# A change to a kernel

A Trainium2 kernel in raw Bass. Each change is traced through the code before it is run; then its result is given, and at the end why.

## The inputs

From the reference program:

~~~python
D_MODEL = 1024
BATCH = 1
SEQ = 1024
DEPTH = 2
N_META = 16
HEAD_DIM = 64
RWKV_HEADS = 8
RWKV_WIDTH = RWKV_HEADS * HEAD_DIM
DECAY_LORA = 64
ICLR_LORA = 64
GATE_LORA = 160
GN_EPS = 64e-5
MLA_HEADS = 8
QK_NOPE_DIM = 64
QK_ROPE_DIM = 32
V_HEAD_DIM = 64
Q_LORA_RANK = 256
KV_LORA_RANK = 256
ROPE_THETA = 10000.0
ATTN_BLOCK = 128
MLA_WIDTH = MLA_HEADS * V_HEAD_DIM
D_FF = 2816
CONV_WIDTH = 3
N_BRANCHES = 2
RWKV_COLS = 3 * RWKV_WIDTH + DECAY_LORA + ICLR_LORA + GATE_LORA
MLA_COLS = Q_LORA_RANK + KV_LORA_RANK + QK_ROPE_DIM
GATE_COLS = N_BRANCHES * D_MODEL
IN_COLS = RWKV_COLS + MLA_COLS + GATE_COLS
DEEPNORM_ALPHA = float((2 * DEPTH) ** 0.25)
DEEPNORM_BETA = float((8 * DEPTH) ** -0.25)
LN_EPS = 1e-5
RMS_EPS = 1e-6
kernel_name = "hybrid_rwkv7_mla_convffn_deepnorm"
~~~

The reference program's inputs, by name, type and shape:

~~~text
x: float32 [1, 1024, 1024]
meta_tokens: float32 [16, 1024]
ln_in_g: float32 [1024]
ln_in_b: float32 [1024]
w_in: float32 [2, 1024, 4416]
mu_shift: float32 [2, 1824]
w0: float32 [2, 512]
w_lora_up: float32 [2, 64, 512]
a0: float32 [2, 512]
a_lora_up: float32 [2, 64, 512]
g_lora_up: float32 [2, 160, 512]
k_k: float32 [2, 512]
k_a: float32 [2, 512]
r_k: float32 [2, 8, 64]
lnx_g: float32 [2, 512]
lnx_b: float32 [2, 512]
q_norm_g: float32 [2, 256]
w_uq: float32 [2, 256, 768]
kv_norm_g: float32 [2, 256]
w_uk: float32 [2, 256, 512]
w_uv: float32 [2, 256, 512]
w_proj_rwkv: float32 [2, 512, 1024]
w_proj_mla: float32 [2, 512, 1024]
w_out: float32 [2, 1024, 1024]
ln1_g: float32 [2, 1024]
ln1_b: float32 [2, 1024]
w_up: float32 [2, 1024, 5632]
conv_w: float32 [2, 3, 5632]
conv_b: float32 [2, 5632]
w_down: float32 [2, 2816, 1024]
ln2_g: float32 [2, 1024]
ln2_b: float32 [2, 1024]
~~~

## The kernel

This version passes the check below. Parts that the changes do not touch are left out, as marked.

~~~python
import itertools
import math
from contextlib import ExitStack
import concourse.bass as bass
from concourse import mybir
F32 = mybir.dt.float32
F32R = mybir.dt.float32r
ACT = mybir.ActivationFunctionType
ALU = mybir.AluOpType
AX = mybir.AxisListType
P = 128
DM = 1024
SEQ = 1024
META = 16
T = SEQ + META
DEPTH = 2
KD = DM // P
NB = 3
NW = 348
TP = NB * NW
CH = 104
NC = T // CH
HEADS = 8
BLK = 128
# ... lines 25 to 32 left out
HD = 64
RW = HEADS * HD
RT = RW // P
DECAY_LORA, ICLR_LORA, GATE_LORA = 64, 64, 160
G1 = GATE_LORA - P
# ... lines 38 to 40 left out
NOPE, ROPE = 64, 32
# ... lines 42 to 46 left out
FT = FF // P
# ... lines 48 to 58 left out
SB = 26
NBL = CH // SB
# ... lines 61 to 69 left out
class Count:
    def __init__(self, sem, credit=0, step=1):
        self.sem, self.credit, self.step = sem, credit, step
    def of(self, n):
        return n * self.step + self.credit * self.step
    def give(self, eng):
        eng.sem_inc(self.sem, self.credit * self.step)
class Steps:
    def __init__(self, sem, names):
        self.sem, self.names, self.per, self.at = sem, list(names), len(names), 0
# ... lines 80 to 82 left out
    def did(self, ins, name):
        assert self.names[self.at] == name, (self.names[self.at], name)
        self.at = (self.at + 1) % self.per
        ins.then_inc(self.sem, 1)
    def of(self, i, name, back=0):
        value = i * self.per + (1 - back) * self.per + self.names.index(name) + 1
        assert not isinstance(value, int) or value > 0, (i, name, back)
        return value
class Phase:
    FIRST = 180
    LATE = 3
    def __init__(self, nc, *names):
        self.nc, self.names = nc, names
    def __enter__(self):
        self.stack = ExitStack()
        self.sems = [self.stack.enter_context(self.nc.semaphore(n, num=self.FIRST + i)) for i, n in enumerate(self.names)]
        self.block_cm = self.nc.Block()
        self.block = self.block_cm.__enter__()
        return self.block, self.sems
    def __exit__(self, *e):
        self.block_cm.__exit__(*e)
        nums = sorted(s.num for s in self.sems)
        assert nums == list(range(nums[0], nums[0] + len(nums)))
        self.nc.all_engine_barrier(sems_to_clear=range(nums[0], nums[-1] + 1))
        self.stack.close()
def build(nc, a, out):
    ds = bass.ds
    cursor = [0]
    def place(name, shape, dt, at):
        n = 4
        for s in shape[1:]:
            n *= s
        t = nc.alloc_sbuf_tensor_at(name, shape, dt, offset=at)
        cursor[0] = at + (n + 31) // 32 * 32
        return t
    def after(name, shape, dt=F32):
        return place(name, shape, dt, cursor[0])
    cursor[0] = 16512
# ... lines 121 to 124 left out
    w_raw = [after(f"w_raw{i}", [P, 1024]) for i in range(2)]
    w_hi, w_lo = [], []
# ... lines 127 to 138 left out
    base = cursor[0]
    EPS_LN, EPS_RMS, EPS_GN, LN_SCALE = (consts[:, i:i + 1] for i in range(4))
    psum = nc.alloc_psum_tensor("psum", [P, 8, 512], F32)
    pset = [psum[:, 0:NB, 0:NW], psum[:, NB:2 * NB, 0:NW]]
    def dram(name, shape):
        return nc.dram_tensor(name, shape, F32, kind="Internal").ap()
    q_d = dram("q_scratch", [HEADS, QK, TP])
    k_d = dram("k_scratch", [HEADS, QK, TP])
    v_d = dram("v_scratch", [NC, CH, RW])
# ... lines 148 to 153 stand in the diff
    f_d = dram("f_scratch", [FT, P, T])
    wsum_d = dram("wsum_scratch", [4, MF, P, KF, P])
    acc_d = dram("acc_scratch", [KD, P, TP])
    inv_d = dram("inverse_scratch", [2, NBL, NC, HEADS, SB, SB])
    V_MU, V_W0, V_A0, V_KK, V_KA, V_RK, V_LG, V_LB = 0, 15, 19, 23, 27, 31, 35, 39
    V_QN, V_KN, V_L1G, V_L1B, V_L2G, V_L2B, V_CW = 43, 45, 47, 55, 63, 71, 79
    def chunks3(ap):
        return ap.rearrange("p (b n) -> p b n", b=NB)
    def two(ap):
        return ap.rearrange("p (b n) -> p b n", b=2)
    def nrange(n):
        return slice(n * NW, (n + 1) * NW)
    def product(bank, kt, lhs_hi, lhs_lo, rhs_hi, rhs_lo, ready=None):
        last = None
# ... lines 168 to 190 left out
    def keep_warm(bank, n):
        for _ in range(n):
            nc.tensor.matmul(psum[0:CH, bank, 0:4 * CH], ident[0:CH, 0:CH], pair_mask[:, :], start=True, stop=True)
    def product32(bank, pairs):
        last = None
        for k, (w, x) in enumerate(pairs):
            for n in range(NB):
                last = nc.tensor.matmul(bank[:, n, :], w, x[:, nrange(n)], start=(k == 0),
                                        stop=(k == len(pairs) - 1))
        return last
# ... lines 201 to 204 left out
    def split_unit(pool, u, s, loads, loaded, hi_done, split, free, width=1024):
# ... lines 206 to 211 left out
    def split_next(pool, u, hi_done, lo_done, width=1024):
        nc.gpsimd.tensor_tensor(w_hi[u][:, 0:width], w_raw[u][:, 0:width], consts[:, 4:5].broadcast_to([P, width]), ALU.mult).then_inc(hi_done, 1)
        pool.wait_ge(hi_done, u + 1)
        nc.gpsimd.tensor_tensor(w_lo[u][:, 0:width], w_raw[u][:, 0:width], w_hi[u][:, 0:width], ALU.subtract).then_inc(lo_done, 1)
        pool.wait_ge(lo_done, u + 1)
    def stream(s5):
        loaded0, loaded1, hi_done, split, used = s5
# ... lines 219 to 230 left out
    def mixed_unit(l):
# ... lines 232 to 234 left out
        raw = w_raw[0][:, :].rearrange("p (k n) -> p k n", k=KD)
        return [(raw[:, :, c:c + n], w[:, :, at:at + n]) for c, n, at in mix]
    cursor[0] = base + 4 * (TP + 1) + 12
# ... lines 238 to 273 left out
    with Phase(nc, "const_loaded", "inv_loaded", "act_steps", "dve_steps", "pool_steps", "pe_tr", "pe_rows", "rows_loaded", "first0_in", "first1_in", "ident_in", "first_up", "diag_zero", "diag_in",
               *[f"tok{i}_loaded" for i in range(NC)]) as (block, sm):
        const_loaded, inv_loaded, act_s, dve_s, pool_s, pe_tr, pe_rows, rows_loaded = sm[0:8]
        first_in, ident_in, first_up = sm[8:10], sm[10], sm[11]
        diag_zero, diag_in = sm[12:14]
        tok_loaded = sm[14:]
        acts, dves, pools = Steps(act_s, act_names), Steps(dve_s, dve_names), Steps(pool_s, pool_names)
# ... lines 281 to 360 left out
        def _(act):
# ... lines 362 to 381 left out
            for g, chunks in enumerate(in_groups):
                c0, n = chunks[0], len(chunks)
                for k in range(KD):
# ... lines 385 to 388 left out
                    acts.did(nc.scalar.activation(hst[m % 4][:, 0:n * CH], psum[:, 6 + k % 2 if g else k, 0:n * CH], ACT.Identity,
                                                  bias=inv[:, KD + k:KD + k + 1], scale=inv[:, k:k + 1]), f"aff{g}_{k}")
# ... lines 391 to 452 left out
            pe.wait_ge(dves.sem, dves.of(0, "pad1"))
# ... lines 454 to 485 left out
    gate_landed = [landing("gate_landed", l, 2) for l in range(DEPTH)]
    def layer(l):
        w_in_v = a["w_in"][l].rearrange("(k p) n -> p k n", p=P)
        vecs = vecs_of[l]
        cursor[0] = base
        gd1 = after("gd1", [P, TP + 1])
        gd0_at = cursor[0]
        gd0 = after("gd0", [P, TP])
        lora_x = after("lora_x", [P, TP])
        rwkv_base = cursor[0]
# ... lines 496 to 523 left out
        cursor[0] = qn_at
# ... lines 525 to 531 left out
        cursor[0] = pair_at
# ... lines 533 to 543 left out
        cursor[0] = early_at
# ... lines 545 to 555 left out
        with Phase(nc, "raw0_loaded", "raw1_loaded", "hi_done", "split", "used", "act_steps", "dve_steps", "pe_tile",
# ... lines 557 to 560 left out
            hi_done, split, used = sm[2:5]
# ... lines 562 to 674 left out
                pe.wait_ge(acts.sem, acts.of(0, "sq0"))
# ... lines 676 to 689 left out
                        pe.wait_ge(acts.sem, acts.of(0, "gd1"))
# ... lines 691 to 831 left out
        cursor[0] = rwkv_base
# ... lines 833 to 837 left out
        cursor[0] = ident_at + 512
# ... lines 839 to 845 left out
        cursor[0] = raw1_at + 4 * row_bytes
# ... lines 847 to 898 left out
        pe_n, act_n, dve_n, pool_n = [], [], [], []
# ... lines 900 to 931 left out
        with Phase(nc, "pe_steps", "act_steps", "dve_steps", "pool_steps", "qk00_in", "qk01_in", "qk10_in", "qk11_in", "v0_in", "v1_in", "y0_out",
                   "next_in", "next_hi", "next_lo", "pads", "next_tile") as (block, sm):
            pes, acts, dves, pools = Steps(sm[0], pe_n), Steps(sm[1], act_n), Steps(sm[2], dve_n), Steps(sm[3], pool_n)
            qk_in, v_in, y_out = (sm[4:6], sm[6:8]), sm[8:10], (sm[10], y_landed[l])
            next_in, next_hi, next_lo, pads, next_tile = sm[11:16]
# ... lines 937 to 940 left out
            def row_taken(m):
                g, b, e, part = row_order[m]
# ... lines 943 to 960 left out
            def _(sp):
# ... lines 962 to 969 left out
                def load_values(g):
                    if g >= 2:
                        sp.wait_ge(pes.sem, pes.of(0, f"O{PS * (g - 1) - 1}"))
                    cols = slice(g * P, (g + 1) * P)
# ... lines 974 to 997 left out
            def _(pool):
# ... lines 999 to 1003 left out
                def add(n):
# ... lines 1005 to 1020 left out
                    else:
                        part = acc_[0:kb, :, off:off + w]
# ... lines 1023 to 1026 left out
                for n in range(NS):
# ... lines 1028 to 1030 left out
                    if quarter_at(n):
                        u, q = quarter_at(n)
                        cols = slice(256 * q, 256 * q + 256)
# ... lines 1034 to 1042 left out
            def _(pe):
# ... lines 1044 to 1071 left out
                def scores(n, e):
# ... lines 1073 to 1082 left out
                    keys, cols = slice(c * BLK, c * BLK + kb), slice(q0, q0 + w)
# ... lines 1084 to 1139 left out
            def _(act):
# ... lines 1141 to 1160 left out
                for n in range(NS):
# ... lines 1162 to 1168 left out
                    if s in HALF_AT and g + 1 < RT:
# ... lines 1170 to 1173 left out
                        for h in range(2):
                            cols = slice(h * TP // 2, (h + 1) * TP // 2)
# ... lines 1176 to 1178 left out
            def _(dve):
# ... lines 1180 to 1193 left out
                def low(g, x, e):
                    p = g % 2
                    lo, raw, hi = (k_lo, k_raw, k_hi) if x == "k" else (q_lo, q_raw, q_hi)
                    if g:
                        dve.wait_ge(acts.sem, acts.of(0, f"hi{g}_{x}{e}_1"))
                    dves.did(nc.vector.tensor_tensor(lo[p][e][:, :], raw[p][e][:, :], hi[p][e][0:QK, :], ALU.subtract), f"lo{g}_{x}{e}")
# ... lines 1200 to 1219 left out
        cursor[0] = rwkv_base
# ... lines 1221 to 1223 left out
        diff = [after(f"diff{i}", [P, TP]) for i in range(2)]
        mu = [after(f"mu{i}", [P, 1]) for i in range(2)]
# ... lines 1226 to 1252 stand in the diff
            outs = [Count(o, 1, 16) for o in (sm[9], rkv_landed[l])]
            next_in = sm[10]
# ... lines 1255 to 1260 stand in the diff
            def _(sp):
                def wsum_load(k):
# ... lines 1263 to 1273 left out
                for u in range(nt):
# ... lines 1275 to 1277 left out
                    elif u >= 2:
                        wsum_store(u - 2)
                        if u < KF:
# ... lines 1281 to 1288 stand in the diff
                    sp.dma_start(rkv[:, n, :], rkv_d[n * RT]).then_inc(next_in, 16)
                for s in range(2):
                    sp.wait_ge(split.sem, split.of(nt + s + 1))
                    sp.dma_start(kview(KD)(w_raw[s]), w_in_v[:, :, GATE0 + s * P:GATE0 + (s + 1) * P]).then_inc(first_in[s], 16)
                sp.wait_ge(first_in[1], 16)
                for b in range(2):
                    sp.wait_ge(wsum_out[b], 16 * ((KF + 1 - b) // 2))
                sp.wait_ge(next_in, 16 * 4)
            @block.gpsimd
            def _(pool):
# ... lines 1299 to 1309 left out
                used.give(pool)
                sums.give(pool)
                pool.sem_inc(hi_done.sem, 2)
                for u in range(nt):
# ... lines 1314 to 1322 stand in the diff
                    pe.wait_ge(split.sem, split.of(u + 1))
                    product(pset[s], KD, wtile(w_hi[s], KD), wtile(w_lo[s], KD), hk(h_hi), hk(h_lo)).then_inc(used.sem, 1)
                pe.sem_inc(used.sem, 1)
                tile(1, 1)
                with pe.Fori(0, nt // 2) as i:
                    for s in range(2):
# ... lines 1329 to 1341 stand in the diff
                apre.give(act)
# ... lines 1343 to 1348 stand in the diff
                    apre.did(nc.scalar.activation(chunks3(raw_p[s][:, 1:TP + 1]), pset[s], ACT.Copy), ("raw_a", "raw_b")[s])
                act.wait_ge(dpre.sem, dpre.of(0, "m_c"))
# ... lines 1351 to 1363 stand in the diff
                dpre.give(dve)
                dves.give(dve)
                def shift(raw, d, dst, m, rows, names, me, d_done):
                    me.did(nc.vector.tensor_tensor(d[rows, :], raw[rows, 0:TP], raw[rows, 1:TP + 1], ALU.subtract), names[0])
                    dve.wait_ge(me.sem, d_done)
                    me.did(nc.vector.scalar_tensor_tensor(dst, d[rows, :], m, raw[rows, 1:TP + 1], ALU.mult, ALU.add), names[1])
                for s in range(2):
                    dpre.did(nc.vector.memset(raw_p[s][:, 0:1], 0.0), f"pad{s}")
                for s, dst in enumerate((lora_x, gd0)):
                    n = "ab"[s]
                    dve.wait_ge(apre.sem, apre.of(0, "raw_" + n))
                    shift(raw_p[s], diff[s], dst[:, :], vecs[:, 12 + s:13 + s], slice(0, P), ("d_" + n, "m_" + n), dpre, dpre.of(0, "d_" + n))
# ... lines 1376 to 1388 stand in the diff
        cursor[0] = rwkv_base
        y = after("y", [P, RT, TP])
# ... lines 1391 to 1394 left out
        cursor[0] = rest_at
# ... lines 1396 to 1409 left out
        PQ = [slice(0, 4), slice(4, 8), slice(8, NC)]
        CUT = SB // 2
        def ct(t):
# ... lines 1413 to 1426 stand in the diff
            dve_n += [f"{n}{j}" for n in ("b", "alpha", "kap", "rho", "beta")]
            dve_n += [f"lo{g + 2}", f"lo{g + 3}"] + (solve_names(j - 1, 0) if j else []) + [f"bon{j}", f"lo{g + 4}"] + (solve_names(j - 1, 1) if j else [])
        g = 3 * RT
        pe_n += [f"G{u}" for u in range(g, NGT)]
# ... lines 1431 to 1457 stand in the diff
                    if j == RT - 1:
                        sp.wait_ge(rkv_landed[l], 16 * (3 * RT // 2 + 1))
                    sp.dma_start(rkv[:, 1, :], rkv_d[j + RT]).then_inc(k_in, 16)
                    for n in (0, 2):
                        sp.dma_start(rkv[:, n, :], rkv_d[j + n * RT]).then_inc(rkv_in, 16)
                def blocks_in(j):
                    if j:
                        sp.wait_ge(dves.sem, dves.of(0, f"I{j - 1}_t"))
                    sp.wait_ge(adg_out.sem, adg_out.of(j + 1))
                    sp.dma_start(blk[:, :, :], adg_d[j].rearrange("b u s i -> (b u) s i")).then_inc(blk_in.sem, 16)
                def pairs_out(j):
                    sp.wait_ge(acts.sem, acts.of(0, f"pa{j}_21"))
                    for b in range(NBL):
                        rows = slice(b * SB, (b + 1) * SB)
                        sp.dma_start(adg_d[j, b].rearrange("u s i -> s u i"), adg[rows, :, :, rows].rearrange("s c e i -> s (c e) i")).then_inc(adg_out.sem, 16)
                def inverses(j):
                    sp.wait_ge(dves.sem, dves.of(0, f"I{j}_t"))
                    for n, t in enumerate((ti, tit)):
# ... lines 1476 to 1482 stand in the diff
                    g = 3 * j
# ... lines 1484 to 1488 left out
                        blocks_in(j - 1)
# ... lines 1490 to 1496 stand in the diff
                blocks_in(RT - 1)
                weights(NGT - 1)
                sp.wait_ge(prep_out.sem, prep_out.of(RT))
                sp.wait_ge(bonus_out.sem, bonus_out.of(RT))
                for c in range(2):
                    sp.dma_start(pc[c][:, :, :], prep_d[c]).then_inc(next_in, 16)
                    sp.dma_start(vc[c][:, :, :], rkv_d[2 * RT:3 * RT, :, c * CH:(c + 1) * CH].rearrange("j p t -> p j t")).then_inc(next_in, 16)
                inverses(RT - 1)
                sp.wait_ge(inv_out.sem, inv_out.of(RT))
                sp.wait_ge(next_in, 16 * 4)
            @block.tensor
            def _(pe):
                pes.give(pe)
# ... lines 1510 to 1516 stand in the diff
                        pe.wait_ge(dves.sem, dves.of(0, f"beta{j}"))
                    if q or j:
                        pe.wait_ge(acts.sem, acts.of(0, f"pa{j}_{q - 1}1" if q else f"pa{j - 1}_21"))
                    for n, c in enumerate(range(NC)[PQ[q]]):
                        for e in range(2):
                            rows = slice(e * HD, (e + 1) * HD)
                            last = nc.tensor.matmul(psum[0:CH, 6 + e, n * CH:(n + 1) * CH], prep[rows, c, BETA, :], prep[rows, c, 0, :], start=True, stop=True)
                    pes.did(last, f"P{j}_{q}")
                for j in range(RT):
# ... lines 1526 to 1539 stand in the diff
                    pe.wait_ge(dves.sem, dves.of(0, f"rk{j}"))
                    pes.did(product32(two, [(head_ones[:, :], rk[:, :])]), f"bn{j}")
                    blocks(j, 1)
                    gate(g + 2, one, (acts.sem, acts.of(0, f"g{g + 1}")))
                    blocks(j, 2)
                for u in range(3 * RT, NGT):
                    if u == 3 * RT:
                        free = (dves.sem, dves.of(0, f"bon{RT - 1}"))
                    else:
                        free = (acts.sem, acts.of(0, f"g{u - 2}"))
# ... lines 1550 to 1553 left out
            def _(act):
                acts.give(act)
                def hi(u):
                    act.wait_ge(raw_in[u % 2].sem, raw_in[u % 2].of(u // 2 + 1))
# ... lines 1558 to 1560 left out
                def gate(u, bank):
                    act.wait_ge(pes.sem, pes.of(0, f"G{u}"))
                    if u >= 2:
                        act.wait_ge(gate_out[u % 2].sem, gate_out[u % 2].of(u // 2))
                    acts.did(nc.scalar.activation(chunks3(gst[u % 2][:, :]), bank, ACT.Sigmoid), f"g{u}")
                    act.wait_ge(acts.sem, acts.of(0, f"g{u}"))
                    act.dma_start(gate_d[u], gst[u % 2][:, :]).then_inc(gate_out[u % 2].sem, 16)
                def blocks(j, q):
                    act.wait_ge(pes.sem, pes.of(0, f"P{j}_{q}"))
                    if j and q == 0:
                        act.wait_ge(adg_out.sem, adg_out.of(j))
                    for e in range(2):
                        dst = adg[:, PQ[q], e, :]
# ... lines 1574 to 1592 stand in the diff
                    acts.did(nc.scalar.activation(sqn[:, :], sqn[:, :], ACT.Exp, scale=-0.5), f"rn{j}")
                    if j == 0:
                        hi(1)
                    if j:
                        act.wait_ge(prep_out.sem, prep_out.of(j))
# ... lines 1598 to 1607 left out
                    act.wait_ge(dves.sem, dves.of(0, f"beta{j}"))
                    act.dma_start(prep_d[:, :, j, :].rearrange("c p x -> p c x"),
                                  prep[:, :, :, :].rearrange("p c q n -> p c (q n)")).then_inc(prep_out.sem, 16)
# ... lines 1611 to 1630 left out
            def _(dve):
# ... lines 1632 to 1647 left out
                def solve_first(j):
                    if j:
                        dve.wait_ge(inv_out.sem, inv_out.of(j))
# ... lines 1651 to 1653 left out
                    dve.wait_ge(blk_in.sem, blk_in.of(j + 1))
# ... lines 1655 to 1661 left out
                dve.wait_ge(reset_in, 16)
                dve.wait_ge(mid_pad, 1)
                for j in range(RT):
                    g = 3 * j
# ... lines 1666 to 1672 stand in the diff
                    dve.wait_ge(pes.sem, pes.of(0, f"ss{j}"))
                    dves.did(ts(chunks3(sqn[:, :]), one, 1e-24, None, ALU.max), f"ssm{j}")
                    mine(f"mid{j}")
                    dves.did(tt(ct(cum), ct(cum), mid[:, 0:NC].unsqueeze(2).broadcast_to([P, NC, CH]), ALU.subtract), f"cen{j}")
# ... lines 1677 to 1683 stand in the diff
                    dve.wait_ge(rkv_in, j * 32 + 32)
                    dves.did(stt(kp[:, :], kp[:, :], 1.0, rkv[:, 1, :], ALU.add, ALU.mult), f"kp{j}")
                    mine(f"kp{j}")
                    if j:
                        dve.wait_ge(bonus_out.sem, bonus_out.of(j))
# ... lines 1689 to 1691 left out
                    dve.wait_ge(acts.sem, acts.of(0, f"rn{j}"))
# ... lines 1693 to 1716 left out
        cursor[0] = rwkv_base
        cursor[0] = chunks_end
# ... lines 1719 to 1724 left out
        cursor[0] = w_at
# ... lines 1726 to 1738 left out
        pe_n, act_n, dve_n = [], [], []
        for k in range(-2, NC):
# ... lines 1741 to 1746 left out
            act_n += only(s, "rhs#", "un#", "y#") + only(f, "tok#_0", "tok#_1", "tok#_2", "tok#_3")
            dve_n += only(n, "ym#_0") + only(f, "am#_0", "am#_1") + only(n, "x#", "xt#_0") + only(f, "am#_2", "am#_3") + only(s, "h#a0", "h#a1", "h#b0", "h#b1")
            dve_n += only(n, "ym#_1") + only(f, "am#_4", "am#_5") + only(n, "xt#_1") + only(f, "xe#", "am#_6", "am#_7", "xte#")
        G1R = slice(ROPE, ROPE + G1)
# ... lines 1751 to 1758 stand in the diff
            B_AT, B_Y0, B_Y1, B_X, B_XT, B_S0, B_S1 = 0, 2, 3, 4, 5, 6, 7
            TRB = (2, 4, 3, 2)
            @block.sync
# ... lines 1762 to 1767 stand in the diff
                    sp.dma_start(pc[c % 3][:, :, :], prep_d[c]).then_inc(chunk_in[c % 3], 16)
                    sp.dma_start(vc[c % 3][:, :, :], rkv_d[2 * RT:3 * RT, :, c * CH:(c + 1) * CH].rearrange("j p t -> p j t")).then_inc(chunk_in[c % 3], 16)
                for c in range(NC):
# ... lines 1771 to 1776 left out
                    if c == 4:
                        sp.wait_ge(gate_low, 1)
                        for n in (0, 2):
                            sp.dma_start(g96[n * G1:(n + 1) * G1, 1:TP + 1].bitcast(F32), g0_hi[G1R, :].bitcast(F32)).then_inc(gate_moved, 16)
                sp.wait_ge(gate_moved, 32)
            @block.gpsimd
            def _(pool):
                pool.wait_ge(gate_high, 1)
                nc.gpsimd.tensor_tensor(g96[G1R, 1:TP + 1], gd1[G1R, 1:TP + 1], g0_hi[G1R, :], ALU.subtract).then_inc(gate_low, 1)
                pool.wait_ge(gate_high, 2)
                nc.gpsimd.tensor_tensor(g0_lo[:, :], gd0[:, :], g0_hi[:, :], ALU.subtract).then_inc(gate_low, 1)
            @block.tensor
            def _(pe):
# ... lines 1790 to 1868 left out
                def state_terms(c):
# ... lines 1870 to 1875 left out
                    for j in range(RT):
                        for e in range(2):
                            rows, cols = slice(e * HD, (e + 1) * HD), slice(j * P + e * HD, j * P + (e + 1) * HD)
                            mm(psum[rows, B_S0, cols], t_[:, j, 2 * P + e * HD:2 * P + (e + 1) * HD], t_[:, j, rows], start=(j == 0), stop=False, skip_group_check=True)
                    for j in range(RT):
                        for e in range(2):
                            rows, cols = slice(e * HD, (e + 1) * HD), slice(j * P + e * HD, j * P + (e + 1) * HD)
# ... lines 1883 to 1928 left out
            def _(act):
                acts.give(act)
                for k in range(-2, NC):
                    s, n, f = at_stage(k)
                    if s is not None:
                        act.wait_ge(pes.sem, pes.of(0, f"R{s}"))
                        acts.did(nc.scalar.activation(rhs[:, :, :].rearrange("p h d -> p (h d)"), psum[0:CH, B_S0, :], ACT.Copy), f"rhs{s}")
                        act.wait_ge(pes.sem, pes.of(0, f"U{s}"))
                        acts.did(nc.scalar.activation(un[:, :, :].rearrange("p h d -> p (h d)"), psum[0:CH, B_S1, :], ACT.Copy, scale=-1.0), f"un{s}")
# ... lines 1938 to 1946 stand in the diff
                            act.wait_ge(pes.sem, pes.of(0, f"tr{f}_{j}"))
                            acts.did(nc.scalar.activation(tokc[f % 2][:, j, :], psum[0:CH, TRB[j], 0:3 * P], ACT.Copy), f"tok{f}_{j}")
            @block.vector
            def _(dve):
                tt = nc.vector.tensor_tensor
                dves.give(dve)
                nc.vector.scalar_tensor_tensor(centre[:, :], head_ones[:, :], -1.0 / HD, ident[:, :], ALU.mult, ALU.add).then_inc(centre_done, 1)
                def mine(name):
                    dve.wait_ge(dves.sem, dves.of(0, name))
                def masks(c, j):
                    if c >= 3 and j == 0:
                        dve.wait_ge(pes.sem, pes.of(0, f"O{c - 3}"))
                    if c == 1 and j == 0:
                        dve.wait_ge(gate_landed[l], 16 * (NGT // 2))
# ... lines 1961 to 1963 left out
                def half(t, first):
# ... lines 1965 to 1992 left out
                def state_update(c):
                    dve.wait_ge(pes.sem, pes.of(0, f"H{c}"))
                    new = psum[:, B_S0, :].rearrange("p (j d) -> p j d", j=RT)
                    for e in range(2):
                        rows, cols = slice(e * HD, (e + 1) * HD), slice(e * HD, (e + 1) * HD)
                        dves.did(tt(st_bd[rows, :, cols], st_bd[rows, :, cols], new[rows, :, cols], ALU.add), f"h{c}a{e}")
                    for e in range(2):
                        rows, cols = slice(e * HD, (e + 1) * HD), slice(e * HD, (e + 1) * HD)
# ... lines 2001 to 2033 left out
        cursor[0] = rwkv_base + (4 * RT * TP + 31) // 32 * 32
# ... lines 2035 to 2047 left out
        cursor[0] = max(cursor[0], gt_end)
# ... lines 2049 to 2057 left out
        cursor[0] = low_at
# ... lines 2059 to 2071 left out
        cursor[0] = low_row[2] + ROW
# ... lines 2073 to 2079 left out
        PRODUCTS = ("P1", "P6", "P2", "P5", "P7", "P3", "P4")
# ... lines 2081 to 2142 left out
        cursor[0] = lsq_end
# ... lines 2144 to 2147 left out
        cursor[0] = lsq_end
# ... lines 2149 to 2202 left out
            act.wait_ge(n.act.sem, n.act.of(0, "ln"))
# ... lines 2204 to 2519 left out
            act.wait_ge(n.act.sem, n.act.of(0, "ln"))
# ... lines 2521 to 2593 left out
        CONV, FAST = range(NCONV), range(NCONV, FT)
        LAST_ORDER = ("P1", "P6", "P5", "P2", "P7", "P3", "P4")
        LAST = FT - 1
        pe_n = [f"{x_}{p}" for p in CONV for x_ in "gv"] + [f"{n}_{p}" for p in FAST for n in (PRODUCTS if p < LAST else LAST_ORDER)]
        act_n, dve_n = [], []
# ... lines 2599 to 2623 left out
        with Phase(nc, "m_raw0_loaded", "m_raw1_loaded", "m_hi_done", "m_split", "m_used", "o_steps", "n1_pe", "n1_act", "n1_dve",
# ... lines 2625 to 2651 left out
            ga = Steps(sm[30], ["sq0", "sq1", "sq2", "ln0", "sq3", "ln1", "xh1", "ln2", "ln3", "xh3", "wg", "w96"]
                       + [f"rs{j}" for j in range(RT)] + [f"hi{j}" for j in range(RT)])
# ... lines 2654 to 2658 left out
            m1s = Steps(sm[39], ["m0", "z0", "lo0", "m1", "z1", "lo1"])
# ... lines 2660 to 2670 left out
            CUTS = ((0, 5), (5, KF))
            HALVES = ((0, 6), (6, KF))
# ... lines 2673 to 3041 left out
                def square(j):
                    ga.did(nc.scalar.activation(grs[:, j, :], y[:, j, :], ACT.Square), f"sq{j}")
# ... lines 3044 to 3277 left out
                def low(j):
                    dve.wait_ge(ga.sem, ga.of(0, f"hi{j}"))
                    gd.did(nc.vector.tensor_tensor(y_lo[:, j, :], gt[j % 2][:, :], y_hi[:, j, :], ALU.subtract), f"lo{j}")
# ... lines 3281 to 3527 left out
    half = ROPE // 2
# ... lines 3529 to 3567 left out
~~~

## The check

Each version is built for the chip and then run in the instruction-level simulator with its race detector on. The run must end, and the outputs must be finite and agree with the reference within bounds. A version can fail by a data race, a semaphore race, a deadlock, NaN or inf, wrong values, a read of memory that it has not written, or a refusal by the build. The simulator fills memory that was never written with NaN and refuses most reads of bytes that still belong to an earlier tile.

## Change 1, to the kernel above

~~~diff
--- before.py
+++ after.py
@@ -148,6 +148,7 @@
     ymla_d = dram("ymla_scratch", [RT, P, TP])
     rkv_d = dram("rkv_scratch", [3 * RT, P, TP])
     bonus_d = dram("bonus_scratch", [RT, P, TP])
+    gd_d = dram("gd_scratch", [2, P, TP])
     gate_d = dram("gate_scratch", [2 * KD, P, TP])
     prep_d = dram("prep_scratch", [NC, P, RT, 4 * CH])
     adg_d = dram("pairs_scratch", [RT, NBL, 2 * NC, SB, SB])
@@ -1226,27 +1227,50 @@
         mix_end = cursor[0]
         wsum = [place(f"wsum{i}", [P, 4, MF * P], F32, 229344 - (2 - i) * 16 * MF * P) for i in range(2)]
         cursor[0] = rwkv_base
+        sqn = after("sqn", [P, TP])
         cum = after("cum", [P, TP])
-        sqn = after("sqn", [P, TP])
+        sw = after("sw", [P, TP])
         kk = after("kk", [P, TP])
-        kp = after("kp", [P, TP])
         rk = after("rk", [P, TP])
         bon = rk
-        sw = after("sw", [P, TP])
         rate = after("rate", [P, TP])
+        kp = after("kp", [P, TP])
         prep = after("prep", [P, NC, 4, CH])
         rkv = after("rkv", [P, 3, TP])
-        w_l = after("w_l", [P, P])
+        up_rest = after("up_rest", [P, RW], F32R)
         reset = after("reset", [P, T])
         gate_end = cursor[0]
         assert max(mix_end, gate_end) <= 229344 - 2 * 16 * MF * P
         assert rwkv_base + 7 * (4 * TP) + 4 * 4 * T >= mix_end
-        pre_act = ["raw_a", "raw_b", "tanh", "sg0", "sg1"]
-        pre_dve = ["pad0", "pad1", "d_a", "m_a", "d_b", "m_b", "d_c", "m_c"]
+        G1R = slice(ROPE, ROPE + G1)
+        WD, AD = slice(0, DECAY_LORA), slice(DECAY_LORA, P)
+        R0, R1, R2 = base, gd0_at, rwkv_base - (4 * TP + 31) // 32 * 32
+        xa = place("xa", [P, TP], F32R, R0)
+        ww_hi = place("ww_hi", [P, RW], F32R, R1)
+        aa_hi = place("aa_hi", [P, RW], F32R, R1 + 4 * RW)
+        xw = place("xw", [P, TP], F32R, R2)
+        cursor[0] = mix_end
+        low_hi = after("low_hi", [P, TP], F32R)
+        low_lo = after("low_lo", [P, TP], F32R)
+        ww_raw = after("ww_raw", [P, RW])
+        aa_raw = after("aa_raw", [P, RW])
+        ww_own = after("ww_own", [P, RW], F32R)
+        aa_own = after("aa_own", [P, RW], F32R)
+        assert cursor[0] <= mix_end + 4 * T * 4, cursor[0]
+        def up_product(bank, s, j):
+            part, x, w = (WD, AD)[s], (xw, xa)[s], (ww_hi, aa_hi)[s]
+            cols = slice(j * P, (j + 1) * P)
+            for n in range(NB):
+                nc.tensor.matmul(bank[:, n, :], w[:, cols], x[:, nrange(n)], start=True, stop=False)
+            for n in range(NB):
+                last = nc.tensor.matmul(bank[:, n, :], up_rest[part, cols], x[part, nrange(n)], start=False, stop=True)
+            return last
+        pre_act = ["raw_a", "raw_b", "tanh", "sg0", "sg1", "h_x", "h_w", "h_a"]
+        pre_dve = ["pad0", "pad1", "d_a", "m_a", "d_b", "m_b", "d_c", "m_c", "l_x", "l_w", "l_a"]
         with Phase(nc, "raw0_loaded", "raw1_loaded", "hi_done", "split", "used", "act_pre", "dve_pre",
                    "act_steps", "dve_steps", "out0", "next_in",
                    "lora_in", "first0_in", "first1_in", "first_hi", "first_lo", "lora_up",
-                   "wsum0_in", "wsum1_in", "wsum0_out", "wsum1_out", "wsum_steps") as (block, sm):
+                   "wsum0_in", "wsum1_in", "wsum0_out", "wsum1_out", "wsum_steps", "up_in", "gd_out", "first_acts") as (block, sm):
             loaded, hi_done, split, used = stream(sm[0:5])
             apre, dpre = Steps(sm[5], pre_act), Steps(sm[6], pre_dve)
             acts, dves = Steps(sm[7], ["raw0", "raw1"]), Steps(sm[8], ["mu0", "d0", "m0", "mu1", "d1", "m1"])
@@ -1255,6 +1279,7 @@
             lora_in, first_in, first_hi, first_lo, lora_up = sm[11], sm[12:14], sm[14], sm[15], sm[16]
             nt = 3 * RT
             wsum_in, wsum_out = sm[17:19], sm[19:21]
+            up_in, gd_out, first_acts = sm[22:25]
             sums = Steps(sm[21], [f"{n}{k}" for k in range(KF) for n in ("s1_", "s3_", "s2_", "s4_")])
             w_dn = a["w_down"][l]
             @block.sync
@@ -1281,8 +1306,6 @@
                             wsum_load(u)
                 wsum_store(KF - 1)
                 sp.wait_ge(y_landed[l], 16 * (RT * NG // 2))
-                sp.dma_start(w_l[0:DECAY_LORA, :], a["w_lora_up"][l, :, 0:P]).then_inc(lora_in, 16)
-                sp.dma_start(w_l[DECAY_LORA:P, :], a["a_lora_up"][l, :, 0:P]).then_inc(lora_in, 16)
                 sp.dma_start(reset[:, :], a["c_reset"]).then_inc(next_in, 16)
                 sp.wait_ge(outs[0].sem, outs[0].of(RT + 1))
                 for n in (1, 0, 2):
@@ -1314,9 +1337,6 @@
                     split_unit(pool, u + 2, u % 2, u // 2 + 1, loaded, hi_done, split, (used.sem, used.of(u + 1)))
                     if u < KF:
                         weight_sums(u)
-                pool.wait_ge(first_in[0], 16)
-                pool.wait_ge(used.sem, used.of(nt + 1))
-                split_next(pool, 0, first_hi, first_lo)
             @block.tensor
             def _(pe):
                 def tile(u, s):
@@ -1329,13 +1349,12 @@
                         pe.wait_ge(apre.sem, apre.of(0, ("raw_a", "raw_b")[s]))
                         pe.wait_ge(acts.sem, acts.of(i, f"raw{s}", 1))
                         tile(i * 2 + (2 + s), s)
-                pe.wait_ge(lora_in, 32)
-                pe.wait_ge(apre.sem, apre.of(0, "tanh"))
+                pe.wait_ge(lora_in, 16 * 6)
+                pe.wait_ge(dpre.sem, dpre.of(0, "l_a"))
                 for s in range(2):
-                    rows = slice(s * DECAY_LORA, P if s else DECAY_LORA)
                     pe.wait_ge(acts.sem, acts.of(nt // 2 - 1, f"raw{s}"))
-                    product32(pset[s], [(w_l[rows, :], lora_x[rows, :])]).then_inc(lora_up, 1)
-                keep_warm(7, 3)
+                    up_product(pset[s], s, 0).then_inc(lora_up, 1)
+                keep_warm(7, 6)
                 pe.wait_ge(lora_up, 2)
             @block.scalar
             def _(act):
@@ -1343,6 +1362,9 @@
                 acts.give(act)
                 for s in range(2):
                     outs[s].give(act)
+                for half in (WD, AD):
+                    act.dma_start(ww_raw[half, :], a["w_lora_up"][l]).then_inc(up_in, 16)
+                    act.dma_start(aa_raw[half, :], a["a_lora_up"][l]).then_inc(up_in, 16)
                 for s in range(2):
                     act.wait_ge(used.sem, used.of(s + 1))
                     act.wait_ge(dpre.sem, dpre.of(0, "pad1"))
@@ -1351,13 +1373,49 @@
                 apre.did(nc.scalar.activation(lora_x[0:DECAY_LORA, :], lora_x[0:DECAY_LORA, :], ACT.Tanh), "tanh")
                 apre.did(nc.scalar.activation(gd0[:, :], gd0[:, :], ACT.Sigmoid), "sg0")
                 apre.did(nc.scalar.activation(gd1[ROPE:ROPE + G1, 1:TP + 1], gd1[ROPE:ROPE + G1, 1:TP + 1], ACT.Sigmoid), "sg1")
-                with act.Fori(0, nt // 2) as i:
+                act.wait_ge(apre.sem, apre.of(0, "tanh"))
+                apre.did(nc.scalar.activation(low_hi[:, :], lora_x[:, :], ACT.Copy), "h_x")
+                act.wait_ge(up_in, 16 * 4)
+                apre.did(nc.scalar.activation(ww_own[:, :], ww_raw[:, :], ACT.Copy), "h_w")
+                apre.did(nc.scalar.activation(aa_own[:, :], aa_raw[:, :], ACT.Copy), "h_a")
+                def gate_inputs_out():
+                    act.wait_ge(apre.sem, apre.of(0, "sg1"))
+                    act.dma_start(gd_d[0], gd0[:, :]).then_inc(gd_out, 16)
+                    act.dma_start(gd_d[1, G1R], gd1[G1R, 1:TP + 1]).then_inc(gd_out, 16)
+                    act.wait_ge(dpre.sem, dpre.of(0, "l_x"))
+                    act.dma_start(xw[WD, :].bitcast(F32), low_hi[WD, :].bitcast(F32)).then_inc(lora_in, 16)
+                    act.dma_start(xw[AD, :].bitcast(F32), low_lo[WD, :].bitcast(F32)).then_inc(lora_in, 16)
+                def low_rank_in():
+                    act.wait_ge(gd_out, 32)
+                    act.dma_start(xa[AD, :].bitcast(F32), low_hi[AD, :].bitcast(F32)).then_inc(lora_in, 16)
+                    act.dma_start(xa[WD, :].bitcast(F32), low_lo[AD, :].bitcast(F32)).then_inc(lora_in, 16)
+                    act.wait_ge(apre.sem, apre.of(0, "h_a"))
+                    act.dma_start(ww_hi[:, :].bitcast(F32), ww_own[:, :].bitcast(F32)).then_inc(lora_in, 16)
+                    act.dma_start(aa_hi[:, :].bitcast(F32), aa_own[:, :].bitcast(F32)).then_inc(lora_in, 16)
+                for i in range(nt // 2):
                     for s in range(2):
                         act.wait_ge(used.sem, used.of(i * 2 + (3 + s)))
-                        act.wait_ge(dves.sem, dves.of(i, f"m{s}", 1))
+                        if i:
+                            act.wait_ge(dves.sem, dves.of(i, f"m{s}", 1))
                         acts.did(nc.scalar.activation(chunks3(raw_p[s][:, 1:TP + 1]), pset[s], ACT.Copy), f"raw{s}")
+                        if i == nt // 2 - 1 and s == 1:
+                            for n, (dst, bias) in enumerate(((sw, V_W0), (rate, V_A0))):
+                                act.wait_ge(lora_up, n + 1)
+                                if n:
+                                    act.wait_ge(dves.sem, dves.of(i, "m0"))
+                                nc.scalar.activation(chunks3(dst[:, :]), pset[n], ACT.Sigmoid, bias=vecs[:, bias:bias + 1]).then_inc(first_acts, 1)
+                            act.wait_ge(next_in, 16 * 4)
+                            nc.scalar.activation(sqn[:, :], rkv[:, 1, :], ACT.Square, scale=vecs[:, V_KK:V_KK + 1]).then_inc(first_acts, 1)
                         act.wait_ge(dves.sem, dves.of(i, f"m{s}"))
                         act.dma_start(rkv_d[i * 2 + s], mixed_p[s][:, :]).then_inc(outs[s].sem, 16)
+                        if i == nt // 2 - 1 and s == 0:
+                            act.wait_ge(first_in[0], 16)
+                            act.wait_ge(used.sem, used.of(nt + 1))
+                            nc.scalar.activation(w_hi[0][:, :], w_raw[0][:, :], ACT.Copy).then_inc(first_hi, 1)
+                    if i == 1:
+                        gate_inputs_out()
+                    if i == 2:
+                        low_rank_in()
                 act.wait_ge(outs[0].sem, outs[0].of(nt // 2))
             @block.vector
             def _(dve):
@@ -1376,13 +1434,23 @@
                 rows = slice(ROPE, ROPE + G1)
                 shift(gd1, diff2, gd1[rows, 1:TP + 1], vecs[rows, 14:15], rows, ("d_c", "m_c"), dpre, dpre.of(0, "d_c"))
                 dve.wait_ge(dpre.sem, dpre.of(0, "m_c"))
-                with dve.Fori(0, nt // 2) as i:
+                def low(dst, raw, high, hi_name, name):
+                    dve.wait_ge(apre.sem, apre.of(0, hi_name))
+                    dpre.did(nc.vector.tensor_tensor(dst, raw, high, ALU.subtract), name)
+                low(low_lo[:, :], lora_x[:, :], low_hi[:, :], "h_x", "l_x")
+                low(up_rest[WD, :], ww_raw[WD, :], ww_own[WD, :], "h_w", "l_w")
+                low(up_rest[AD, :], aa_raw[AD, :], aa_own[AD, :], "h_a", "l_a")
+                for i in range(nt // 2):
                     for s in range(2):
-                        dve.wait_ge(dves.sem, dves.of(i, f"m{s}", 1))
-                        dves.did(nc.vector.tensor_copy(mu[s][:, :], vecs[:, ds(i * 2 + s, 1)]), f"mu{s}")
+                        if i:
+                            dve.wait_ge(dves.sem, dves.of(i, f"m{s}", 1))
+                        dves.did(nc.vector.tensor_copy(mu[s][:, :], vecs[:, i * 2 + s:i * 2 + s + 1]), f"mu{s}")
                         dve.wait_ge(acts.sem, acts.of(i, f"raw{s}"))
                         dve.wait_ge(outs[s].sem, outs[s].of(i))
                         shift(raw_p[s], diff[s], mixed_p[s][:, :], mu[s][:, :], slice(0, P), (f"d{s}", f"m{s}"), dves, dves.of(i, f"d{s}"))
+                        if i == nt // 2 - 1 and s == 0:
+                            dve.wait_ge(first_hi, 1)
+                            nc.vector.tensor_tensor(w_lo[0][:, :], w_raw[0][:, :], w_hi[0][:, :], ALU.subtract).then_inc(first_lo, 1)
         cursor[0] = gate_end
         gst = [after(f"gst{i}", [P, TP]) for i in range(2)]
         rest_at = cursor[0]
@@ -1413,14 +1481,14 @@
             return t[:, 0:T].rearrange("p (c n) -> p c n", n=CH)
         def vcol(v, j):
             return vecs[:, v + j:v + j + 1]
-        pe_n, act_n, dve_n = [], ["sq0"], []
+        pe_n, act_n, dve_n = [], [], []
         def solve_names(j, part):
             ends = [f"I{j}_{n}{i}" for i in (range(CUT) if part == 0 else range(CUT, SB - 1)) for n in "ms"]
             return [f"I{j}_z", f"I{j}_d"] + ends if part == 0 else ends + [f"I{j}_t"]
         for j in range(RT):
             g = 3 * j
             pe_n += ([f"zw{j}", f"za{j}"] if j else []) + [f"ss{j}", f"G{g}", f"G{g + 1}", f"P{j}_0", f"bn{j}", f"P{j}_1", f"G{g + 2}", f"P{j}_2"]
-            act_n += [f"{n}{j}" for n in ("sw", "a", "ln", "rn")] + (["hi1"] if j == 0 else [])
+            act_n += [f"{n}{j}" for n in (("sw", "a") if j else ()) + ("ln", "rn")] + (["hi1"] if j == 0 else [])
             act_n += [f"{n}{j}" for n in ("eA", "eR", "eB", "eK", "eD")] + [f"hi{g + 2}", f"g{g}", f"hi{g + 3}", f"g{g + 1}", f"hi{g + 4}"]
             act_n += [f"pa{j}_00", f"pa{j}_01", f"pa{j}_10", f"pa{j}_11"] + ([f"sq{j + 1}"] if j + 1 < RT else []) + [f"g{g + 2}", f"pa{j}_20", f"pa{j}_21"]
             dve_n += [f"{n}{j}" for n in ("cum", "mid", "ssm", "cen", "cumx", "dsum", "t", "kp", "rk", "kk")] + (["lo1"] if j == 0 else [])
@@ -1431,27 +1499,22 @@
         act_n += [f"hi{g + 2}", f"g{g}", f"hi{g + 3}", f"g{g + 1}", f"g{g + 2}", f"g{g + 3}"]
         dve_n += [f"lo{g + 2}"] + solve_names(RT - 1, 0) + [f"lo{g + 3}"] + solve_names(RT - 1, 1)
         with Phase(nc, "raw0_loaded", "raw1_loaded", "pe_steps", "act_steps", "dve_steps",
-                   "rkv_in", "w_in", "reset_in", "bonus_out", "prep_out", "gate0_out", "mid_pad",
+                   "rkv_in", "reset_in", "bonus_out", "prep_out", "gate0_out", "mid_pad",
                    "adg_out", "blk_in", "inv_out", "k_in", "next_in") as (block, sm):
             raw_in = [Count(s, 0, 16) for s in sm[0:2]]
             pes, acts, dves = Steps(sm[2], pe_n), Steps(sm[3], act_n), Steps(sm[4], dve_n)
-            rkv_in, w_got, reset_in = sm[5:8]
-            bonus_out, prep_out = Count(sm[8], 0, 16), Count(sm[9], 0, 16)
-            gate_out = [Count(s, 0, 16) for s in (sm[10], gate_landed[l])]
-            mid_pad = sm[11]
-            k_in, next_in = sm[15:17]
-            adg_out, blk_in, inv_out = Count(sm[12], 0, 16 * NBL), Count(sm[13], 0, 16), Count(sm[14], 0, 32 * NBL)
+            rkv_in, reset_in = sm[5:7]
+            bonus_out, prep_out = Count(sm[7], 0, 16), Count(sm[8], 0, 16)
+            gate_out = [Count(s, 0, 16) for s in (sm[9], gate_landed[l])]
+            mid_pad = sm[10]
+            k_in, next_in = sm[14:16]
+            adg_out, blk_in, inv_out = Count(sm[11], 0, 16 * NBL), Count(sm[12], 0, 16), Count(sm[13], 0, 32 * NBL)
             @block.sync
             def _(sp):
                 def weights(u):
                     if u >= 3:
                         sp.wait_ge(dves.sem, dves.of(0, f"lo{u - 2}"))
                     sp.dma_start(kview(KD)(w_raw[u % 2]), w_in_v[:, :, GATE0 + u * P:GATE0 + (u + 1) * P]).then_inc(raw_in[u % 2].sem, 16)
-                def lora(j):
-                    if j >= 2:
-                        sp.wait_ge(pes.sem, pes.of(0, f"za{j - 1}"))
-                    sp.dma_start(w_l[0:DECAY_LORA, :], a["w_lora_up"][l, :, j * P:(j + 1) * P]).then_inc(w_got, 16)
-                    sp.dma_start(w_l[DECAY_LORA:P, :], a["a_lora_up"][l, :, j * P:(j + 1) * P]).then_inc(w_got, 16)
                 def mixed(j):
                     if j:
                         sp.wait_ge(dves.sem, dves.of(0, f"bon{j - 1}"))
@@ -1476,7 +1539,7 @@
                         for b in range(NBL):
                             sp.dma_start(inv_d[n, b, :, 2 * j:2 * j + 2].rearrange("c e i s -> c e (i s)"),
                                          t[b * NP_:(b + 1) * NP_, :, :].rearrange("u i s -> u (i s)")).then_inc(inv_out.sem, 16)
-                for sem, n in ((w_got, 2), (raw_in[0].sem, 1), (k_in, 1), (reset_in, 1), (rkv_in, 2), (raw_in[1].sem, 1)):
+                for sem, n in ((raw_in[0].sem, 1), (k_in, 1), (reset_in, 1), (rkv_in, 2), (raw_in[1].sem, 1)):
                     sp.sem_inc(sem, 16 * n)
                 weights(2)
                 for j in range(RT):
@@ -1490,7 +1553,6 @@
                     weights(g + 4)
                     weights(g + 5)
                     if j + 1 < RT:
-                        lora(j + 1)
                         mixed(j + 1)
                 pairs_out(RT - 1)
                 inverses(RT - 2)
@@ -1510,7 +1572,8 @@
                 def gate(u, bank, free):
                     if u >= 1:
                         pe.wait_ge(dves.sem, dves.of(0, f"lo{u}"))
-                    pe.wait_ge(*free)
+                    if free is not None:
+                        pe.wait_ge(*free)
                     pes.did(product(bank, KD, wtile(g_hi[u % 3], KD), wtile(g_lo[u % 3], KD), hk(h_hi), hk(h_lo)), f"G{u}")
                 def blocks(j, q):
                     if q == 0:
@@ -1526,14 +1589,13 @@
                     g = 3 * j
                     one, two = pset[j % 2], pset[1 - j % 2]
                     if j:
-                        pe.wait_ge(w_got, j * 32 + 32)
                         pe.wait_ge(dves.sem, dves.of(0, f"bon{j - 1}"))
-                        pes.did(product32(one, [(w_l[0:DECAY_LORA, :], lora_x[0:DECAY_LORA, :])]), f"zw{j}")
+                        pes.did(up_product(one, 0, j), f"zw{j}")
                         pe.wait_ge(acts.sem, acts.of(0, f"g{g - 1}"))
-                        pes.did(product32(two, [(w_l[DECAY_LORA:P, :], lora_x[DECAY_LORA:P, :])]), f"za{j}")
-                    pe.wait_ge(acts.sem, acts.of(0, f"sw{j}"))
+                        pes.did(up_product(two, 1, j), f"za{j}")
+                        pe.wait_ge(acts.sem, acts.of(0, f"sw{j}"))
                     pes.did(product32(one, [(head_ones[:, :], sqn[:, :])]), f"ss{j}")
-                    gate(g, two, (acts.sem, acts.of(0, f"a{j}")))
+                    gate(g, two, (acts.sem, acts.of(0, f"a{j}")) if j else None)
                     gate(g + 1, one, (dves.sem, dves.of(0, f"ssm{j}")))
                     blocks(j, 0)
                     pe.wait_ge(acts.sem, acts.of(0, f"g{g}"))
@@ -1574,19 +1636,16 @@
                         acts.did(nc.scalar.activation(dst, psum[0:CH, 6 + e, 0:dst.shape[1] * CH].rearrange("p (u n) -> p u n", n=CH), ACT.Copy), f"pa{j}_{q}{e}")
                 def square(j):
                     act.wait_ge(k_in, j * 16 + 16)
-                    if j:
-                        act.wait_ge(dves.sem, dves.of(0, f"beta{j - 1}"))
+                    act.wait_ge(dves.sem, dves.of(0, f"beta{j - 1}"))
                     acts.did(nc.scalar.activation(sqn[:, :], rkv[:, 1, :], ACT.Square, scale=vcol(V_KK, j)), f"sq{j}")
-                square(0)
                 for j in range(RT):
                     g = 3 * j
                     one, two = pset[j % 2], pset[1 - j % 2]
                     if j:
                         act.wait_ge(pes.sem, pes.of(0, f"zw{j}"))
-                    acts.did(nc.scalar.activation(chunks3(sw[:, :]), one, ACT.Sigmoid, bias=vcol(V_W0, j)), f"sw{j}")
-                    if j:
+                        acts.did(nc.scalar.activation(chunks3(sw[:, :]), one, ACT.Sigmoid, bias=vcol(V_W0, j)), f"sw{j}")
                         act.wait_ge(pes.sem, pes.of(0, f"za{j}"))
-                    acts.did(nc.scalar.activation(chunks3(rate[:, :]), two, ACT.Sigmoid, bias=vcol(V_A0, j)), f"a{j}")
+                        acts.did(nc.scalar.activation(chunks3(rate[:, :]), two, ACT.Sigmoid, bias=vcol(V_A0, j)), f"a{j}")
                     act.wait_ge(dves.sem, dves.of(0, f"ssm{j}"))
                     acts.did(nc.scalar.activation(sqn[:, :], sqn[:, :], ACT.Ln), f"ln{j}")
                     act.wait_ge(acts.sem, acts.of(0, f"ln{j}"))
@@ -1666,7 +1725,7 @@
                     one, two = pset[j % 2], pset[1 - j % 2]
                     if j:
                         mine(f"beta{j - 1}")
-                    dve.wait_ge(acts.sem, acts.of(0, f"sw{j}"))
+                        dve.wait_ge(acts.sem, acts.of(0, f"sw{j}"))
                     dves.did(nc.vector.tensor_tensor_scan(cum[:, 0:T], reset[:, :], sw[:, 0:T], 0.0, ALU.mult, ALU.add), f"cum{j}")
                     mine(f"cum{j}")
                     dves.did(nc.vector.tensor_copy(mid[:, 0:NC], ct(cum)[:, :, MID]), f"mid{j}")
@@ -1677,7 +1736,8 @@
                     mine(f"cen{j}")
                     dves.did(tt(sw[:, 0:T], cum[:, 0:T], sw[:, 0:T], ALU.subtract), f"cumx{j}")
                     dves.did(tt(dsum[:, :], ct(cum)[:, :, CH - 1], mid[:, 1:NC + 1], ALU.add), f"dsum{j}")
-                    dve.wait_ge(acts.sem, acts.of(0, f"a{j}"))
+                    if j:
+                        dve.wait_ge(acts.sem, acts.of(0, f"a{j}"))
                     dves.did(ts(kp[:, :], rate[:, :], 1.0, vcol(V_KA, j), ALU.subtract, ALU.mult), f"t{j}")
                     mine(f"t{j}")
                     dve.wait_ge(k_in, j * 16 + 16)
@@ -1751,8 +1811,9 @@
         g0_hi = place("g0_hi", [P, TP], F32R, rwkv_base - (4 * TP + 31) // 32 * 32)
         g0_lo = place("g0_lo", [P, TP], F32R, gd0_at)
         g96 = place("g96", [P, TP + 1], F32R, base)
-        with Phase(nc, "pe_steps", "act_steps", "dve_steps", "chunk0_in", "chunk1_in", "chunk2_in", "inv0_in", "inv1_in", "zeros", "centre_done", "gate_high", "gate_low", "gate_moved") as (block, sm):
+        with Phase(nc, "pe_steps", "act_steps", "dve_steps", "chunk0_in", "chunk1_in", "chunk2_in", "inv0_in", "inv1_in", "zeros", "centre_done", "gate_high", "gate_low", "gate_moved", "gd0_in", "gd1_in") as (block, sm):
             centre_done, gate_high, gate_low, gate_moved = sm[9:13]
+            gd_in = sm[13:15]
             pes, acts, dves = Steps(sm[0], pe_n), Steps(sm[1], act_n), Steps(sm[2], dve_n)
             chunk_in, inv_in, zeros = sm[3:6], sm[6:8], sm[8]
             NZERO = 3
@@ -1762,6 +1823,8 @@
             def _(sp):
                 for c in range(2):
                     sp.sem_inc(chunk_in[c], 32)
+                sp.dma_start(gd1[G1R, 1:TP + 1], gd_d[1, G1R]).then_inc(gd_in[1], 16)
+                sp.dma_start(gd0[:, :], gd_d[0]).then_inc(gd_in[0], 16)
                 def chunk(c):
                     if c >= 3:
                         sp.wait_ge(pes.sem, pes.of(0, f"O{c - 3}"))
@@ -1938,9 +2001,11 @@
                         act.wait_ge(pes.sem, pes.of(0, f"O{s}"))
                         acts.did(nc.scalar.activation(y[:, :, s * CH:(s + 1) * CH], psum[:, B_S1, 0:RT * CH].rearrange("p (j t) -> p j t", j=RT), ACT.Copy), f"y{s}")
                     if k == 0:
+                        act.wait_ge(gd_in[1], 16)
                         nc.scalar.activation(g0_hi[G1R, :], gd1[G1R, 1:TP + 1], ACT.Copy).then_inc(gate_high, 1)
                     if k == NC - 2:
                         act.wait_ge(gate_moved, 32)
+                        act.wait_ge(gd_in[0], 16)
                         nc.scalar.activation(g0_hi[:, :], gd0[:, :], ACT.Copy).then_inc(gate_high, 1)
                     if f is not None:
                         for j in range(RT):
~~~

### Trace

1. Hunks in order.
 - `gd_d`: DRAM scratch [2, P, TP].
 - Tiles after `rwkv_base` are reordered: sqn, cum, sw, kk, rk, rate, kp, prep, rkv, `up_rest` (for `w_l`), reset.
 - `xa`, `ww_hi`/`aa_hi` and `xw` are laid over gd1, gd0 and lora_x. `low_hi`, `low_lo`, `ww_raw`, `aa_raw`, `ww_own`, `aa_own` go at `mix_end`.
 - `up_product` is added; step lists grow (apre 8, dpre 11); semaphores `up_in`, `gd_out`, `first_acts`.
 - SP loses the w_l loads; Pool loses `split_next`.
 - PE waits `lora_in` 96 and `l_a`, then runs `up_product` in pset[0] and pset[1].
 - ACT and DVE loops are unrolled. ACT gains DMAs, the first sw/rate/sqn and the first w_hi split; DVE gains three residuals and w_lo.
 - The prep phase drops sq0, sw0, a0 and w_in; indices shift.
 - The chunk phase reloads gd1 and gd0 under `gd0_in`, `gd1_in`.

2. Bytes. TP = 1044, so a [P, TP] tile takes 4176, padded to 4192; gd1 (4180) also pads to 4192. R0, R1, R2 are therefore base, +4192, +8384. ww_hi plus aa_hi is 4096, inside gd0. From rwkv_base: sqn 0, cum 4192, sw 8384, kk 12576, rk 16768, rate 20960, kp 25152, prep 29344, rkv 45984, up_rest 58528, reset 60576. The low group is 2·4192 + 4·2048 = 16576, under its asserted 16640. If the mixing tiles are seven slots plus two 32-byte mu, mix_end is 29408 and the low group ends at 45984, exactly where rkv begins. gate_end grows by 1536; the total against the limit cannot be formed from the printed lines.

3. What do the early sw, rate and sqn overwrite? They are written at i = 5, s = 1. Lines 1221 to 1223 are left out, so raw_p, mixed_p and diff2 are not fixed by print. `rate` waits `dves.of(i, "m0")` and sits in slot 5, which is diff[0] when seven slots end in diff, diff; m0 is its last reader. sqn in slot 0 comes after the same wait, so raw_p[0] there would be finished. sw in slot 2 fits diff2, dead since m_c, which ACT waited on. Were mixed_p[0] in slot 2, its outgoing DMA could still be reading it; no printed line shows that.

4. Step counters. The apre calls run raw_a, raw_b, tanh, sg0, sg1, h_x, h_w, h_a; dpre ends m_c, l_x, l_w, l_a. Both match their lists. For i = 0 the back-waits vanish: ACT overwrites raw_p only after `dpre.of(0, "m_c")`, past m_a and m_b. For i = 1, `dves.of(1, "m0", 1)` is 6 + 3 = 9: six credited plus mu0, d0, m0 of trip 0. For i = 5, `used.of(13)` and `used.of(14)` are tiles 12 and 13. PE's register loop still meets the same `acts` values.

5. Are the overlays early? xw takes low_hi and low_lo after `l_x`, DVE's last read of lora_x; tanh and h_x precede it. gd0 and gd1 are stored after sg1, and xa, ww_hi, aa_hi are written only after `act.wait_ge(gd_out, 32)`, the full sum of both stores. ww_own waits `up_in` 64, four DMAs. PE waits 96, six DMAs: two in gate_inputs_out, four in low_rank_in. All are totals, so no partial count can stand for a whole DMA.

6. Arithmetic. ww_raw and aa_raw hold their 64 rows twice. For s = 0 the 128-row matmul gives hi·hi (rows WD) plus hi·lo (rows AD hold low_lo[WD]); up_rest[WD] times xw[WD] adds lo·hi. For s = 1 xa[AD] is the high half, xa[WD] the low, up_rest[AD] the weight residual. Only lo·lo is lost. Each of three banks opens with start and closes with stop; no other group shares the bank. DVE inputs start at the same partition. The F32R operands come from ACT or DVE, or from a bitcast DMA of such values.

7. Can the moved first split hang? At i = 5, s = 0 ACT waits `first_in[0]`. SP loads it after `outs[0].of(RT + 1)`, five stores, all issued by ACT by i = 4, then `split.of(13)`, which needs Pool and PE only. PE's tile 13 needs raw1 of i = 4. DVE waits `first_hi` after m0 and ACT raises it without needing m1. Then `lora_up` needs raw0, raw1 and 96. `next_in` reaches 64: reset plus three rkv loads, all issued before. No cycle. w_hi[0] and w_lo[0] are free because used.of(13) marks tile 12 complete.

8. Do phase-end results need a wait? `first_acts` and `first_lo` are raised and never waited on, while the next phase reads sw, rate, sqn and w_lo[0] bare. Only `all_engine_barrier` stands between. The Trainium skill's PSUM page says sequencer-only increments do not mean completion but a drain does; whether this barrier drains is not printed. Many cross-phase SBUF handoffs of this kernel lean on it, yet PE's `wait_ge(lora_up, 2)` shows an explicit completion wait. This stays a modest risk.

9. Does the y_landed wait protect the new early writes? `y_landed[l]` covers attention stores that outlive their phase. SP waits for it before reset and, formerly, w_l. Now up_rest, where w_l lived nearby, and ww_raw at mix_end are written without it. The stores' source tiles lie in left-out lines, so an overlap is neither shown nor excluded. This is the main open risk, a possible data race.

10. Prep phase. act_n for j = 0 starts ln0, rn0, as the calls do. Credits k_in 16, rkv_in 32, reset_in 16 match data loaded before the barrier. gate(0) with free None writes pset[1], read by ACT before the barrier. For j ≥ 1 PE still waits `bon`, `g` and `sw`. sm indices 14:16 match sixteen names. pc and vc may cover rate and kp; their loads wait `prep_out.of(RT)` and `bonus_out.of(RT)`, after those reads.

11. Chunk phase. gd1 rows 32:64 reload over xa after the barrier; ACT waits gd_in[1] before g0_hi, and Pool follows through gate_high. gd0 is waited on before the second copy. g96 rows 0:32 and 64:96 are not touched by the reload. sm[13:15] matches.

12. Weighing: no printed line proves a fault. The riskiest new accesses are the overlays, closed by `act.wait_ge(gd_out, 32)` and the `l_x` wait, and the rate write, closed by the m0 wait. Unshown placement against y_landed would give a race if anything does. The forecast is a pass with moderate confidence.

Verdict before the run: it passes the check (chance of passing: 66 in 100).

### Result

The version passed the check. It also gave the right result on a Trainium2 chip.

## Why change 1 passed

A near version failed with a data race:

~~~text
RaceCondition: Single-core race (core 0)
READ(lora_x_821) without proper synchronization with prior op WRITE(lora_x_821) which is Activation instruction #304, but this READ is only synchronized with Activation instructions through #303.
Prior Instruction I-5168 : ACT Activation wait:S[dve_pre]>=19 out=[dt.float32@lora_x_821_set:[[1044, 64], [1, 1044]]] in=[dt.float32@lora_x_821_set:[[1044, 64], [1, 1044]], 0, 1, 0] func=ActivationFunctionType.Tanh  update:S[act_pre]++1
Current Instruction I-5171 : ACT Activation out=[dt.float32r@low_hi_4608_set:[[1044, 128], [1, 1044]]] in=[dt.float32@lora_x_821_set:[[1044, 128], [1, 1044]], 0, 1, 0] func=ActivationFunctionType.Copy  update:S[act_pre]++1
~~~

From that version to this one:

~~~diff
--- before.py
+++ after.py
@@ -1232,8 +1232,8 @@
         sw = after("sw", [P, TP])
         kk = after("kk", [P, TP])
-        kp = after("kp", [P, TP])
-        rate = after("rate", [P, TP])
         rk = after("rk", [P, TP])
         bon = rk
+        rate = after("rate", [P, TP])
+        kp = after("kp", [P, TP])
         prep = after("prep", [P, NC, 4, CH])
         rkv = after("rkv", [P, 3, TP])
@@ -1374,4 +1374,5 @@
                 apre.did(nc.scalar.activation(gd0[:, :], gd0[:, :], ACT.Sigmoid), "sg0")
                 apre.did(nc.scalar.activation(gd1[ROPE:ROPE + G1, 1:TP + 1], gd1[ROPE:ROPE + G1, 1:TP + 1], ACT.Sigmoid), "sg1")
+                act.wait_ge(apre.sem, apre.of(0, "tanh"))
                 apre.did(nc.scalar.activation(low_hi[:, :], lora_x[:, :], ACT.Copy), "h_x")
                 act.wait_ge(up_in, 16 * 4)
~~~

Most easily broken is the new copy into `low_hi`. Tanh writes `lora_x[0:DECAY_LORA, :]`, and `h_x` then reads all 128 rows on the same ACT queue, with only `sg0` and `sg1` between. The line `act.wait_ge(apre.sem, apre.of(0, "tanh"))` orders them; its value is 8 + 3 = 11.

The near version lacked that line. Its message names the pair: I-5168, the Tanh that writes `lora_x_821` on 64 rows, and I-5171, the Copy into `low_hi_4608` on 128 rows, which carries no wait and is synchronized only through #303 while the Tanh is #304. The rule comes from the message: a same-engine read needs proper synchronization with the earlier write, here a wait on its completion. The Trainium skill's VectorE page supports it with measured stale reads, a ScalarE accumulator output used as the next op's `scale` among them, but reports that on DVE one intervening op removed the hazard. The near version on a chip: not run.

The reordered `rk`, `rate`, `kp` leaves `rate` at offset 20960 in both versions and does not explain the message. Later links are closed as well: `l_x` waits `h_x`, xw's DMAs wait `l_x`, xa's wait both `gd_out` stores, and PE waits 96 for all six DMAs.

The trace in hindsight. The pass was reached without its main reason. Step 5 closed most of the overlay chain, but took "tanh and h_x precede it" as enough and never tested the link from tanh to `h_x`, the one the near version broke; step 12 does not name that wait either. Step 7's "needs Pool and PE only" is too narrow: the twelfth-unit split waits for PE's tile 10, which waits for ACT's raw0 of trip 3; that trip precedes the `first_in[0]` wait, so its finding of no cycle stands. The recounted offsets, the 16576-byte group, the value 9 and the 96 for six DMAs hold. Steps 3 and 9 rested on left-out placement, step 10 partly, and step 8 on the unprinted barrier. The pass shows no race the simulator detects on those points; the chip run adds right output, not proof of ordering.

To carry over. When a change adds an ACT read of a tile that an earlier ACT instruction writes in place, look for a wait or an explicit drain that covers that write; queue order alone was refused by the race detector here.
